# A change to a kernel

A Trainium2 kernel in raw Bass. Each change is traced through the code before it is run; then its result is given, and at the end why.

## The inputs

From the reference program:

~~~python
D_MODEL = 1024
BATCH = 1
SEQ = 256
DEPTH = 2
FOX_HEADS = 8
FOX_HEAD_DIM = 64
FOX_WIDTH = FOX_HEADS * FOX_HEAD_DIM
MLA_HEADS = 8
MLA_NOPE_DIM = 64
MLA_ROPE_DIM = 32
MLA_V_DIM = 64
MLA_WIDTH = MLA_HEADS * MLA_V_DIM
D_MIX = FOX_WIDTH + MLA_WIDTH
Q_LORA_RANK = 256
KV_LORA_RANK = 128
ROPE_THETA = 10000.0
IN_WIDTH = 3 * FOX_WIDTH + FOX_HEADS + Q_LORA_RANK + KV_LORA_RANK + MLA_ROPE_DIM
Q_BLOCK = 128
N_GROUPS = 8
EXPERTS_PER_GROUP = 4
N_EXPERTS = N_GROUPS * EXPERTS_PER_GROUP
TOP_K_IN_GROUP = 2
D_EXPERT = 256
EXPERT_BLOCK = 128
NORM_EPS = 1e-6
MIX_WIDTH = D_MODEL // 2
RET_HEAD_DIM = 128
RET_HEADS = MIX_WIDTH // RET_HEAD_DIM
RET_CHUNK = 128
ROPE_BASE = 10000.0
RWKV_HEAD_DIM = 64
RWKV_HEADS = MIX_WIDTH // RWKV_HEAD_DIM
DECAY_LORA = 64
AAA_LORA = 64
GATE_LORA = 128
CONV_WIDTH = 3
N_BRANCHES = 3
RET_COLS = 4 * MIX_WIDTH
RWKV_COLS = 3 * MIX_WIDTH + DECAY_LORA + AAA_LORA + GATE_LORA
CONV_COLS = 3 * MIX_WIDTH
N_GROUPS_2 = 4
TOP_K = 2
def setup_inputs(seed=0):
    out = dict(first_inputs(seed))
    for name, value in second_inputs(seed + 1).items():
        if name != "x":
            out[name + "_2"] = value
    return out
def setup_inputs(seed=0):
    import zlib
    import numpy as np
    out = dict(_drawn_inputs(seed))
    spreads = {}
    factors = {'q_norm': 2.889,
     'norm1_g_2': 3.206,
     'norm2_g_2': 3.994,
     'final_norm_g_2': 8.601,
     'b_ada_2': 2.672,
     'b_gate_2': 8.0,
     'ret_gn_g_2': 8.0,
     'rwkv_k_k_2': 17.804,
     'rwkv_gn_g_2': 29.979,
     'b_router_group_2': 22.755,
     'b_router_expert_2': 7.081}
    for name, (base, spread) in spreads.items():
        noise = np.random.default_rng([zlib.crc32(name.encode()), seed]).standard_normal(out[name].shape)
        drawn = base * np.exp(spread * noise) if base else spread * noise
        out[name] = __import__('jax').numpy.asarray(drawn.astype(out[name].dtype))
    for name, factor in factors.items():
        out[name] = (out[name] * factor).astype(out[name].dtype)
    return out
~~~

## The kernel

This version passes the check below. Parts that the changes do not touch are left out, as marked.

~~~python
from contextlib import ExitStack
import numpy as np
import concourse.bass as bass
from concourse import mybir
F32 = mybir.dt.float32
I32 = mybir.dt.int32
ALU = mybir.AluOpType
ACT = mybir.ActivationFunctionType
AX = mybir.AxisListType.X
P = 128
L = 2
T = 256
TT = T // P
D = 1024
KT = D // P
HEADS = 8
HD = 64
# ... lines 18 to 24 left out
MW = 512
MT = MW // P
RH = 4
CH = 32
NCH = P // CH
# ... lines 30 to 35 left out
def constants():
    p = np.arange(P)
    cols = []
    def put(name, a):
        a = np.asarray(a, np.float32).reshape(P, -1)
        at = sum(c.shape[1] for c in cols)
# ... lines 42 to 90 left out
def build(nc, dram, out):
    ctx = ExitStack()
    with ctx:
# ... lines 94 to 96 left out
        def sem(name):
            s = owners[-1].enter_context(nc.semaphore(name))
            layer_sems.append(s)
            return s
        def step(eng, s):
            count = [0]
            def run(ins):
                count[0] += 1
                ins.then_inc(s, 1)
                eng.wait_ge(s, count[0])
            return run
# ... lines 108 to 124 left out
        pc = sb("pc", [P, MT, TT * NCH])
        bank = [ctx.enter_context(nc.psum_tensor(f"bank{i}", [P, 512], F32)) for i in range(8)]
        def K(name, n=P):
            a, b = CONST[name]
            return cst[0:n, a:b]
# ... lines 130 to 138 left out
        def ar(at, *shape, n=P):
            size = int(np.prod(shape))
            v = arena[0:n, at:at + size]
            if len(shape) == 2:
                v = v.rearrange("p (a b) -> p a b", a=shape[0])
            if len(shape) == 3:
                v = v.rearrange("p (a b c) -> p a b c", a=shape[0], b=shape[1])
            return v
# ... lines 147 to 152 left out
        def load(sp, n, src, width=SLOT):
# ... lines 154 to 156 left out
        def load_early(sp, n, src, width=SLOT):
# ... lines 158 to 192 left out
        def setup():
            in_loaded, x_loaded, c_loaded = sem("in_loaded"), sem("x_loaded"), sem("c_loaded")
            sums = norm_sems("n1a0")
            s_dve = sem("setup_dve")
# ... lines 197 to 205 left out
            with nc.Block() as block:
                @block.sync
                def _(sp):
                    sp.dma_start(cst[:], dram["consts"]).then_inc(in_loaded, 16)
                    sp.dma_start(hT[:], dram["x"]).then_inc(x_loaded, 16)
                    sp.dma_start(vecg[:], dram["vecg"]).then_inc(in_loaded, 16)
                    sp.dma_start(pos_i[:, 0:TT], dram["positions"]).then_inc(in_loaded, 16)
                    sp.dma_start(pos_i[:, TT:2 * TT], dram["positions_2"]).then_inc(in_loaded, 16)
                    sp.dma_start(c_all, dram["c_row"]).then_inc(c_loaded, 16)
                    vectors_early(sp, 1, 0, 0)
                    for n, (src, width) in enumerate(first_chunks(1, 0)[0:4]):
                        load(sp, n, src, width)
                @block.vector
                def _(dve):
# ... lines 220 to 228 left out
                    flat, flat2 = ang.rearrange("p a b c -> p (a b c)"), ang2.rearrange("p a b c -> p (a b c)")
# ... lines 230 to 247 left out
                def _(pe):
                    pe.wait_ge(in_loaded, 64)
                    norm_sums(pe, sums, bank[0])
                @block.scalar
                def _(act):
                    act.wait_ge(c_loaded, 16)
                    nc.scalar.activation(c_all, c_all, ACT.Silu)
                    act.wait_ge(x_loaded, 16)
                    norm_squares(act, sums, bank[0], known=True)
                    act.wait_ge(angles, 1)
                    for w, tab in enumerate((rope_tab, ret_tab)):
                        nc.scalar.activation(tab[:, 0], ang2[:, w, :, 0:half[w]], ACT.Sin)
                        nc.scalar.activation(tab[:, 1], ang[:, w, :, 0:half[w]], ACT.Sin)
# ... lines 261 to 313 left out
                def _(sp):
                    for i in range(ADA_P1):
                        ada_load(sp, ada, 0, ADA_P1 * l + i, i, places)
                    if l == 0:
                        for n in range(4, 6):
                            load(sp, n, *first_chunks(1, 0)[n])
                    for n in range(MOE1, MOE1 + 4):
                        load(sp, n, moe1_chunk(l, n))
# ... lines 322 to 346 left out
                def _(act):
                    for b in (0, 2, 4, 6):
                        act.wait_ge(w_used(), b // 2 + 1)
                        nc.scalar.copy(dests[b], bank[b][:, 0:REST if b == 6 else 512])
                @block.vector
                def _(dve):
                    dve.wait_ge(sets[turn[0]]["vec_in"], 48)
                    norm_scale(dve, scaled, V1("attn_norm"), xnT)
                    for b in (1, 3, 5, 7):
                        if b < 7:
                            for i in ((0, 1), (2,), (3,))[b // 2]:
                                ada_dots(dve, ada, 0, ADA_P1 * l + i, i, places, c_all)
                        dve.wait_ge(w_used(), b // 2 + 1)
                        nc.vector.tensor_copy(dests[b], bank[b][:, 0:REST if b == 7 else 512])
# ... lines 361 to 366 left out
        def latents():
            sq_ready, ms_ready, root_ready, lat_ready, turned, lat_T, q_ready, kv_ready, kv_ready2, q_in_sbuf, forget_e, forget_l = (
                sem(f"lat_{n}") for n in ("sq", "ms", "root", "lat", "turned", "T", "q", "kv", "kv2", "qsb", "fe", "fl"))
            s_dve = sem("lat_dve")
# ... lines 371 to 445 left out
        def turn_qk():
            turned = sem("qk_turned")
            with nc.Block() as block:
                @block.tensor
                def _(pe):
                    for b in range(8):
                        src = (qS, kS)[b // 4]
                        for i in range(2):
                            for t in range(TT):
                                last = nc.tensor.transpose(bank[b][0:QKD, T * i + P * t:T * i + P * t + P], src[:, t, 2 * (b % 4) + i, :], K("ident"))
                        last.then_inc(turned, 1)
# ... lines 457 to 461 left out
                def _(act):
                    to_sbuf(act, nc.scalar.copy, (0, 2, 4, 6))
                @block.vector
                def _(dve):
                    to_sbuf(dve, nc.vector.tensor_copy, (1, 3, 5, 7))
        def attention():
# ... lines 468 to 471 left out
            s_dve = sem("att_dve")
# ... lines 473 to 487 left out
            with nc.Block() as block:
# ... lines 489 to 509 left out
                            last = nc.tensor.transpose(bank[2 + h % 2][:, P * i:P * i + P], zb[h % 3][:, P * i:P * i + P], K("ident"))
# ... lines 511 to 526 left out
                def _(dve):
# ... lines 528 to 535 left out
                    def softmax(h):
# ... lines 537 to 540 left out
                        nc.vector.scalar_tensor_tensor(z, score_bank[h % 4][:, 0:COLS], scale[h // HEADS], K("causal"), ALU.mult, ALU.add).then_inc(z_ready, 1)
# ... lines 542 to 566 left out
                def _(act):
# ... lines 568 to 572 left out
                    def to_sbuf(h):
# ... lines 574 to 576 left out
                        nc.scalar.copy(pT[h % 2], bank[2 + h % 2][:, 0:COLS]).then_inc(pT_ready, 1)
# ... lines 578 to 582 left out
        def head_rms_out(l, ada):
            sq_ready, sums_ready, log_ready, rstd_ready, mix_ready, proj_ready = (
                sem(f"mix_{n}") for n in ("sq", "sums", "log", "rstd", "ready", "proj"))
# ... lines 586 to 590 left out
            with nc.Block() as block:
                @block.sync
                def _(sp):
                    for i in range(ADA_HEADS):
                        ada_load(sp, ada, 0, L * ADA_P1 + ADA_HEADS * l + i, ADA_P1 + i, places)
                    for n in range(MOE1 + 4, MOE1 + 6):
                        load(sp, n, moe1_chunk(l, n))
                @block.scalar
                def _(act):
                    nc.scalar.preload_act_table_set("natural_log_exp_and_others")
                    for b in range(4):
                        act.wait_ge(sums_ready, b + 1)
                        nc.scalar.activation(heads[:, 2 * b:2 * b + 2, :], bank[b][:, :].rearrange("p (a t) -> p a t", a=2), ACT.Ln, scale=1.0 / HD, bias=EPS).then_inc(log_ready, 1)
                        act.wait_ge(log_ready, b + 1)
                        nc.scalar.activation(heads[:, 2 * b:2 * b + 2, :], heads[:, 2 * b:2 * b + 2, :], ACT.Exp, scale=-0.5).then_inc(rstd_ready, 1)
                    norm_squares(act, norms, bank[0])
                @block.tensor
                def _(pe):
                    for b in range(4):
                        pe.wait_ge(sq_ready, b + 1)
                        nc.tensor.matmul(bank[b][:, :], K("blk64"), heads[:, 2 * b:2 * b + 2, :], start=True, stop=True).then_inc(sums_ready, 1)
# ... lines 612 to 626 left out
                def _(dve):
# ... lines 628 to 633 left out
                    for n in range(4, 6):
                        for i in range(4):
# ... lines 636 to 643 left out
                            nc.vector.tensor_tensor(hT[:, j, :], hT[:, j, :], out_bank(j)[:, 0:T], ALU.add).then_inc(norms[0], 1)
# ... lines 645 to 648 left out
        rT, kT, vT = (ar(4096 + 1024 * i, MT, T) for i in range(3))
        lowT = ar(7168, 2, T)
        convT = [ar(7680 + 1024 * i, MT, T) for i in range(3)]
        y_ret, y_rwkv, y_conv = (ar(10752 + 1024 * i, MT, T) for i in range(3))
# ... lines 653 to 673 left out
        def project2(l):
            s_dve = sem("p2_dve")
            before = ar(13824, 14, T)
            mu, cw = V2("rwkv_mu_2"), V2("conv_w_2")
            taken = [sem("p2_act_taken"), sem("p2_dve_taken")]
            scaled, shifted = sem("n2a_scaled"), sem("n2a_shifted")
# ... lines 680 to 690 left out
            with nc.Block() as block:
                @block.sync
                def _(sp):
                    for n in range(RING, MERGE + RING):
                        load2(sp, l, n)
                @block.tensor
                def _(pe):
                    for i, (n, d, width) in enumerate(loads):
# ... lines 699 to 702 left out
                        if i >= 8:
                            pe.wait_ge(taken[i % 2], (i - 8) // 2 + 1)
# ... lines 705 to 708 left out
                        else:
                            w = chunk(n, KT, 2 * P if n == LORA else MW)
                            for j in range(2):
                                for k in range(KT):
                                    if i == 0 and j == 0:
                                        pe.wait_ge(shifted, k + 1)
                                    col = P * (j + 2 * (not first))
# ... lines 716 to 718 left out
                def take(eng, copy, i):
                    eng.wait_ge(w_used(), loads[i][0] + 1)
                    copy(loads[i][1], bank[i % 8][:, 0:loads[i][2]]).then_inc(taken[i % 2], 1)
                @block.scalar
                def _(act):
                    norm_shift(act, scaled, shifted, mod[:, 0:8])
                    for i in range(0, len(loads), 2):
                        take(act, nc.scalar.copy, i)
                @block.vector
                def _(dve):
                    then = step(dve, s_dve)
                    def taken_up_to(n):
                        dve.wait_ge(taken[0], (n + 1) // 2)
                        dve.wait_ge(taken[1], n // 2)
                    def convolve():
# ... lines 734 to 739 left out
                        for d in (1, 2):
                            for j in range(MT):
                                col = (2 - d) * MT + j
# ... lines 743 to 775 left out
        def retention(l):
            turned, qk_ready, s_ready, st_ready, o_ready, o_taken = (sem(f"ret_{n}") for n in ("turned", "qk", "s", "st", "o", "taken"))
            tr = [ar(7680 + 512 * i, RH, P) for i in range(5)]
            st = [ar(13824 + 512 * i, RH, P) for i in range(2)]
            state = ar(14848, RH, P)
            with nc.Block() as block:
                @block.scalar
                def _(act):
                    nc.scalar.activation(sgT, sgT, ACT.Silu)
                @block.vector
                def _(dve):
                    for i in range(5):
                        dve.wait_ge(turned, i + 1)
                        nc.vector.tensor_copy(tr[i], bank[i][:, :]).then_inc(qk_ready, 1)
                    dve.wait_ge(s_ready, 1)
                    nc.vector.tensor_copy(state, bank[7][:, :]).then_inc(st_ready, 1)
                    for t in range(TT):
                        dve.wait_ge(s_ready, t + 2)
                        nc.vector.tensor_tensor(st[t], bank[5 + t][:, :], K("ret_in"), ALU.mult).then_inc(st_ready, 1)
# ... lines 795 to 798 left out
                def _(pe):
                    srcs = [qt[:, 0, :], qt[:, 1, :], kt_[:, 0, :], kt_[:, 1, :], qd.rearrange("p h d -> p (h d)")]
                    for i, x in enumerate(srcs):
                        for h in range(RH):
                            last = nc.tensor.transpose(bank[i][:, P * h:P * h + P], x[:, P * h:P * h + P], K("ident"))
                        last.then_inc(turned, 1)
# ... lines 805 to 821 left out
        def head_norm(tag, y, sq, sums, n, eps, gain, finish):
            mean_ready, flat, sq_ready, var_ready, log_ready, rstd_ready = (sem(f"{tag}_{x}") for x in ("mean", "flat", "sq", "var", "log", "rstd"))
            s_dve = sem(f"{tag}_dve")
            with nc.Block() as block:
                @block.tensor
                def _(pe):
                    for i in range(2):
                        nc.tensor.matmul(bank[i][:, :], K(sums), y[:, 2 * i:2 * i + 2, :], start=True, stop=True).then_inc(mean_ready, 1)
                    for i in range(2):
                        pe.wait_ge(sq_ready, i + 1)
                        nc.tensor.matmul(bank[2 + i][:, :], K(sums), sq[:, 2 * i:2 * i + 2, :], start=True, stop=True).then_inc(var_ready, 1)
                @block.scalar
                def _(act):
                    nc.scalar.preload_act_table_set("natural_log_exp_and_others")
                    for i in range(2):
                        act.wait_ge(flat, i + 1)
                        nc.scalar.activation(sq[:, 2 * i:2 * i + 2, :], y[:, 2 * i:2 * i + 2, :], ACT.Square).then_inc(sq_ready, 1)
                    for i in range(2):
                        act.wait_ge(var_ready, i + 1)
                        nc.scalar.activation(sq[:, 2 * i:2 * i + 2, :], bank[2 + i][:, :].rearrange("p (a t) -> p a t", a=2), ACT.Ln, scale=1.0 / n, bias=eps).then_inc(log_ready, 1)
                        act.wait_ge(log_ready, i + 1)
                        nc.scalar.activation(sq[:, 2 * i:2 * i + 2, :], sq[:, 2 * i:2 * i + 2, :], ACT.Exp, scale=-0.5).then_inc(rstd_ready, 1)
                @block.vector
                def _(dve):
                    then = step(dve, s_dve)
                    for i in range(2):
                        dve.wait_ge(mean_ready, i + 1)
                        nc.vector.scalar_tensor_tensor(y[:, 2 * i:2 * i + 2, :], bank[i][:, :].rearrange("p (a t) -> p a t", a=2), -1.0 / n,
                                                       y[:, 2 * i:2 * i + 2, :], ALU.mult, ALU.add).then_inc(flat, 1)
                    for j in range(MT):
                        dve.wait_ge(rstd_ready, j // 2 + 1)
                        last = nc.vector.scalar_tensor_tensor(y[:, j, :], y[:, j, :], gain[:, j:j + 1], sq[:, j, :], ALU.mult, ALU.mult)
                    then(last)
                    finish(then)
        wT, aT, gT = (ar(7680 + 1024 * i, MT, T) for i in range(3))
        khT, ktT, cumT, icumT, exT = ar(0, MT, T), ar(1024, MT, T), ar(2048, MT, T), ar(3072, MT, T), ar(13824, MT, T)
# ... lines 858 to 864 stand in the diff
            low_ready, lora_ready, s_ready, a_ready, kk_ready, sq_ready, ss_ready, ms_ready, log_ready, kn_ready, cum_ready, ex_in, rk_ready, rk_sum = (
                sem(f"wkv_{n}") for n in ("low", "lora", "s", "a", "kk", "sq", "ss", "ms", "log", "kn", "cum", "exin", "rk", "rksum"))
            s_dve = sem("wkv_dve")
            sumT, sq = y_rwkv, ar(16896, MT, T)
            rkT = wT
            decay = float(np.exp(-0.5))
            inner = ar(14848, MT, T)
            flat = lambda x: x.rearrange("p j t -> p (j t)")
            by_tile = lambda x: x.rearrange("p j (t s) -> p j t s", t=TT)
            with nc.Block() as block:
                @block.scalar
                def _(act):
                    nc.scalar.preload_act_table(ACT.Sigmoid)
# ... lines 878 to 881 left out
                    for j in range(MT):
                        act.wait_ge(lora_ready, 1)
                        nc.scalar.activation(wT[:, j, :], bank[j // 2][:, T * (j % 2):T * (j % 2) + T], ACT.Sigmoid, bias=V2("rwkv_w0_2")[:, j:j + 1]).then_inc(s_ready, 1)
                    for j in range(MT):
# ... lines 886 to 902 left out
                def _(pe):
# ... lines 904 to 910 left out
                    for i in range(2):
                        nc.tensor.matmul(bank[6 + i][:, :], K("blk64"), sq[:, 2 * i:2 * i + 2, :], start=True, stop=True).then_inc(ss_ready, 1)
                    pe.wait_ge(rk_ready, 1)
                    for i in range(2):
                        nc.tensor.matmul(bank[6 + i][:, :], K("blk64"), rkT[:, 2 * i:2 * i + 2, :], start=True, stop=True).then_inc(rk_sum, 1)
                @block.vector
                def _(dve):
# ... lines 918 to 921 left out
                    then(nc.vector.tensor_copy(inner, K("inner").unsqueeze(1).broadcast_to([P, MT, T])))
# ... lines 923 to 925 left out
                    dve.wait_ge(s_ready, MT)
                    nc.vector.tensor_tensor_scan(flat(sumT), flat(inner), flat(wT), 0.0, ALU.mult, ALU.add).then_inc(ex_in, 1)
                    dve.wait_ge(ex_in, 1)
                    nc.vector.tensor_tensor(exT, sumT, wT, ALU.subtract).then_inc(ex_in, 1)
                    for j in range(MT):
                        dve.wait_ge(a_ready, j + 1)
                        last = nc.vector.tensor_scalar(ktT[:, j, :], aT[:, j, :], -1.0, V2("rwkv_k_a_2")[:, j:j + 1], ALU.add, ALU.mult)
                    then(last)
                    then(nc.vector.scalar_tensor_tensor(ktT, ktT, 1.0, kT, ALU.add, ALU.mult))
                    dve.wait_ge(ex_in, 2)
                    for j in range(MT):
# ... lines 937 to 939 left out
                    then(nc.vector.tensor_tensor(khT, khT, sq, ALU.mult))
                    then(nc.vector.tensor_tensor(aT, aT, khT, ALU.mult))
                    dve.wait_ge(cum_ready, 1)
                    nc.vector.tensor_copy(pc[:], cumT.rearrange("p j (c s) -> p j c s", s=CH)[:, :, :, CH - 1])
                    then(nc.vector.tensor_tensor(qrT[:, :, :, 1, :], by_tile(rT), by_tile(cumT), ALU.mult))
                    dve.wait_ge(cum_ready, 2)
                    nc.vector.tensor_tensor(qrT[:, :, :, 0, :], by_tile(exT), by_tile(khT), ALU.mult)
                    dve.wait_ge(cum_ready, 3)
                    nc.vector.tensor_tensor(bT, aT, icumT, ALU.mult)
                    nc.vector.tensor_tensor(kdT, ktT, icumT, ALU.mult)
                    for i in range(2):
                        dve.wait_ge(rk_sum, i + 1)
# ... lines 952 to 968 stand in the diff
                            copy(X[:, 4 * t:4 * t + 4, 0:P], bank[b][:, :].rearrange("p (q d) -> p q d", q=4))
                        else:
                            copy(srcs[i][1][:, t, :], bank[b][:, :])
                @block.scalar
                def _(act):
                    take(act, nc.scalar.copy, 0)
# ... lines 975 to 980 stand in the diff
            s_dve = sem("sol_dve")
            M1, M2 = ar(6144, 4, 2 * P), ar(13824, 4, 2 * P)
            Lm = ar(7168, 4, P)
            powers = [ar(13824, 2, 512), ar(16896, 2, 512)]
            masks = cst[:, CONST["before"][0]:CONST["upto"][1]]
            groups = [(t, h) for t in range(TT) for h in (0, 4)]
            def part(x, h):
                return x[HD * (h % 2):HD * (h % 2) + HD]
            with nc.Block() as block:
                @block.tensor
                def _(pe):
                    for g, (t, h0) in enumerate(groups):
# ... lines 993 to 995 left out
                        for x, b0 in ((kdT, 0), (bT, 2)):
                            for i in range(4):
                                h = h0 + i
                                last = nc.tensor.matmul(bank[b0 + i % 2][:, T * (i // 2):T * (i // 2) + T], part(x, h)[:, h // 2, P * t:P * t + P],
                                                        part(qrT, h)[:, h // 2, t, :, :], start=True, stop=True)
                            last.then_inc(mats, 1)
                        for i in range(4):
                            h = h0 + i
                            last = nc.tensor.matmul(bank[(4, 7)[i % 2]][:, P * (i // 2):P * (i // 2) + P], part(qrT, h)[:, h // 2, t, 0, :], part(bT, h)[:, h // 2, P * t:P * t + P],
# ... lines 1005 to 1007 left out
                        for i in range(4):
                            h = h0 + i
                            nc.tensor.matmul(bank[5][:, HD * i:HD * i + HD], M2[:, i, 0:P], Vtok[:, t, HD * h:HD * h + HD], start=True, stop=True)
# ... lines 1011 to 1043 left out
                def _(act):
                    for g in range(len(groups)):
                        for i in range(7):
                            act.wait_ge(sq_done, 7 * g + i + 1)
                            r, which = (i // 2, i % 2) if i < 6 else (3, 1)
                            nc.scalar.copy(powers[r % 2][:, which, :], bank[2 * (r % 2) + which][:, :]).then_inc(pow_ready, 1)
                @block.vector
                def _(dve):
                    for g, (t, h0) in enumerate(groups):
                        xs = X[:, 4 * t + h0 // 2:4 * t + h0 // 2 + 2, :]
                        ys = y_rwkv[:, h0 // 2:h0 // 2 + 2, P * t:P * t + P]
                        pair = masks.unsqueeze(1).broadcast_to([P, 2, 2 * P])
                        for m, dst in enumerate((M2, M1)):
                            dve.wait_ge(mats, 3 * g + m + 1)
                            for i in range(2):
                                nc.vector.tensor_tensor(dst[:, i:4:2, :], bank[2 * m + i][:, :].rearrange("p (a s) -> p a s", a=2), pair,
                                                        ALU.mult).then_inc(masked, 1)
                        dve.wait_ge(mats, 3 * g + 3)
                        for i in range(2):
                            nc.vector.tensor_tensor(Lm[:, i:4:2, :], bank[(4, 7)[i]][:, 0:T].rearrange("p (a s) -> p a s", a=2),
                                                    K("after").unsqueeze(1).broadcast_to([P, 2, P]), ALU.mult).then_inc(masked, 1)
                        dve.wait_ge(akv_ready, g + 1)
                        nc.vector.tensor_copy(xs[:, :, P:2 * P], bank[5][:, 0:2 * P].rearrange("p (q d) -> p q d", q=2)).then_inc(x_ready, 1)
                        nc.vector.tensor_copy(ys, bank[6][:, 0:T].rearrange("p (a s) -> p a s", a=2)).then_inc(y_set, 1)
                        for r in range(5):
                            dve.wait_ge(x_prod, 5 * g + r + 1)
                            px = bank[5][:, :].rearrange("p (q s) -> p q s", q=2)
                            if r == 0:
                                last = nc.vector.tensor_tensor(xs, xs, px, ALU.subtract)
                            elif r < 4:
                                last = nc.vector.tensor_tensor(xs, xs, px, ALU.add)
                            else:
                                last = nc.vector.scalar_tensor_tensor(xs, px, -1.0, xs, ALU.mult, ALU.subtract)
                            last.then_inc(x_ready, 1)
                        dve.wait_ge(fin_ready, g + 1)
                        dve.wait_ge(y_set, g + 1)
                        rs = qrT[:, h0 // 2:h0 // 2 + 2, t, 1, :]
# ... lines 1081 to 1157 stand in the diff
            ys = (y_ret, y_rwkv, y_conv)
            ada, c_in, c_ready = ada_sems(), sem("mrg_c"), sem("mrg_cready")
            ahead = l + 1 < L
            places, c_raw, c_now = (512, 4608), ar(8704, D), ar(9728, D)
            sg = ar(13824, 4, T)
            tmp = ar(0, 2, T)
            with nc.Block() as block:
                @block.sync
                def _(sp):
                    if ahead:
                        sp.dma_start(c_raw, dram["c_row"]).then_inc(c_in, 16)
                    for n in range(MERGE + RING, OUT2 + RING):
                        if ahead:
                            i = n - MERGE - RING
                            ada_load(sp, ada, l + 1, i, i, places)
                        load2(sp, l, n)
                    if ahead:
                        for i in range(OUT2 - MERGE, ADA_CHUNKS):
                            ada_load(sp, ada, l + 1, i, i, places)
                @block.tensor
                def _(pe):
                    for i in range(3):
                        n = MERGE + 3 * i
                        for d in range(KT):
# ... lines 1182 to 1184 left out
                            if m >= 8:
                                pe.wait_ge(taken, m - 7)
                            w = chunk(n + d // 4, KT, MW)
# ... lines 1188 to 1198 left out
                def _(act):
# ... lines 1200 to 1202 left out
                    for i in range(3):
                        for d in range(KT):
# ... lines 1205 to 1209 left out
                            if m >= 4:
                                act.wait_ge(taken, m - 3)
                            nc.scalar.activation(sg[:, m % 4, :], bank[m % 8][:, 0:T], ACT.Sigmoid, bias=V2("b_gate_2")[:, m:m + 1]).then_inc(gate_ready, 1)
                @block.vector
                def _(dve):
# ... lines 1215 to 1218 left out
                    for m in range(3 * KT):
# ... lines 1220 to 1224 left out
                        if m < KT:
                            nc.vector.tensor_tensor(merged[:, d, :], sg[:, m % 4, :], bank[m % 8][:, T:2 * T], ALU.mult).then_inc(taken, 1)
                        else:
                            nc.vector.tensor_tensor(tmp[:, m % 2, :], sg[:, m % 4, :], bank[m % 8][:, T:2 * T], ALU.mult).then_inc(taken, 1)
                            dve.wait_ge(taken, m + 1)
                            then(nc.vector.tensor_tensor(merged[:, d, :], merged[:, d, :], tmp[:, m % 2, :], ALU.add))
        def project_out2(l):
            proj_ready = sem("o2_proj")
            out_bank = lambda d: bank[(0, 1, 2, 3, 5, 6, 7, 0)[d]]
            norms = norm_sems("n2b")
            with nc.Block() as block:
                @block.sync
                def _(sp):
                    for n in range(MOE2 + 4, MOE2 + RING):
                        load2(sp, l, n)
# ... lines 1240 to 1253 left out
                def _(act):
                    norm_squares(act, norms, bank[4])
                @block.vector
                def _(dve):
                    for d in range(KT):
                        if d % 4 < 3:
                            dve.wait_ge(proj_ready, d // 4 * 3 + d % 4 + 1)
                        else:
                            dve.wait_ge(w_used(), OUT2 + d // 4 + 1)
                        nc.vector.scalar_tensor_tensor(hT[:, d, :], out_bank(d)[:, 0:T], mod[:, 16 + d:17 + d], hT[:, d, :], ALU.mult, ALU.add).then_inc(norms[0], 1)
                    norm_rstd(dve, norms)
# ... lines 1265 to 1272 left out
        QUAD = 4
# ... lines 1274 to 1286 left out
        def moe(tag, feed, n0, f, wr, ng, bias_row, gain, shift, gate_col, after):
# ... lines 1288 to 1293 left out
            logits_ready, gs_ready, ge_ready, zs_ready, ze_ready, tok_turned, tok_taken, sel_ready, rank_ready, tables_ready = (
                sem(f"{tag}_{n}") for n in ("logits", "gs", "ge", "zs", "ze", "turned", "ttaken", "sel", "rank", "tables"))
            s_dve = sem(f"{tag}_dve")
            scaled, lgT_ready, lg_turned = (sem(f"{tag}_{n}") for n in ("scaled", "lgT", "lgturned"))
            shifted = sem(f"{tag}_shifted") if shift is not None else scaled
            norms = norm_sems("nx")
            onehot_ready, low_gathered, high_gathered, low_taken, high_taken, silu_ready, hid_made, hid_turned, hidT_ready, gw_ready, gw_turned, gwT_ready, y1_done, y1_taken, y0_taken, sum_ready = (
                sem(f"{tag}_{n}") for n in ("onehot", "xlow", "xhigh", "xlowtaken", "xhightaken", "silu", "hid", "hidturned", "hidT", "gw", "gwturned", "gwT", "y1", "y1taken", "y0taken", "sum"))
            at = 13572
            lg = ar(at, TT, nr)
            lgT = ar(at + 1000, T, n=nr)
            gs, ge, pen = (ar(at + 100 + 16 * i, TT, ng) for i in range(3))
# ... lines 1306 to 1322 left out
            def used(eng, it, n):
                eng.wait_ge(w_used(), it * per_turn + (n0 + n + 1))
            def rows(e):
                return slice(WIN * e, WIN * e + WIN)
            with nc.Block() as block:
# ... lines 1328 to 1358 left out
                def _(pe):
# ... lines 1360 to 1362 left out
                                last = nc.tensor.transpose(bank[(6, 7, 4, 5)[2 * t + i]][:, P * k:P * k + P], xnT[:, 4 * i + k, P * t:P * t + P], K("ident"))
# ... lines 1364 to 1377 left out
                        last = nc.tensor.transpose(bank[5][:, nr * t:nr * t + nr], lgT[:, P * t:P * t + P], K("ident", nr)[:, 0:nr])
                    last.then_inc(lg_turned, 1)
                    pe.wait_ge(s_dve, 1)
# ... lines 1381 to 1406 left out
                    def item(it, more, first_item=False):
# ... lines 1408 to 1418 left out
                        for o, first in ((gate_bank, 0),) if shared else ((gate_bank, 0), (up_bank, QUAD)):
                            if first:
                                pe.wait_ge(y0_taken, it + 1)
                            for k in range(KT):
# ... lines 1423 to 1425 left out
                                for e in range(QUAD):
                                    at = MW * (QUAD * (k % 2) + e)
# ... lines 1428 to 1438 left out
                            last = nc.tensor.transpose(gate_bank[:, P * j:P * j + P], hid[:, P * j:P * j + P], K("ident"))
# ... lines 1440 to 1442 left out
                            last = nc.tensor.transpose(y0_bank[:, P * t:P * t + P], gw[:, t, :], K("ident"))
# ... lines 1444 to 1446 left out
                        for j in range(ft):
                            n = n_gu + j
                            here(n)
                            for half, o in ((1, y1_bank), (0, y0_bank)):
                                for e in range(QUAD):
                                    at = D * e + MW * half
# ... lines 1453 to 1467 left out
                def _(act):
                    def take_token(i):
                        act.wait_ge(tok_turned, i + 1)
                        nc.scalar.copy(xtok[:, i // 2, MW * (i % 2):MW * (i % 2) + MW], bank[(6, 7, 4, 5)[i]][:, :]).then_inc(tok_taken, 1)
                    def take_low():
                        return nc.scalar.copy(Xw[:, 0:4, :], gather_banks[0][:, :].rearrange("p (d s) -> p d s", d=4)).then_inc(low_taken, 1)
# ... lines 1474 to 1476 left out
                    nc.scalar.copy(lgT, bank[4][0:nr, 0:T]).then_inc(lgT_ready, 1)
# ... lines 1478 to 1480 left out
                    act.wait_ge(gs_ready, 1)
                    nc.scalar.activation(ge, gs, ACT.Exp).then_inc(ge_ready, 1)
# ... lines 1483 to 1488 left out
                    nc.scalar.copy(spare[:, 0:1], K("zeros")).then_inc(y1_taken, 1)
# ... lines 1490 to 1492 left out
                    def item(it, more):
# ... lines 1494 to 1499 left out
                        nc.scalar.copy(hidT[:, 0:ft, :], gate_bank[:, 0:f].rearrange("p (j s) -> p j s", j=ft)).then_inc(hidT_ready, 1)
                        act.wait_ge(y1_done, it + 1)
                        nc.scalar.copy(Yw[:, MW:D], y1_bank[:, :]).then_inc(y1_taken, 1)
# ... lines 1503 to 1510 left out
                def _(pool):
                    nc.gpsimd.memset(gate_tab[:, NE * TT:(NQ + 1) * QUAD * TT], 0.0)
                    nc.gpsimd.memset(gwT, 0.0)
                    nc.gpsimd.memset(Yw, 0.0).then_inc(gwT_ready, 1)
                @block.vector
                def _(dve):
                    then = step(dve, s_dve)
                    def slots_of(ranks):
                        return nc.vector.tensor_tensor(onehot.rearrange("p t (e s) -> p t e s", e=QUAD), iota.unsqueeze(1).unsqueeze(1).broadcast_to([P, TT, QUAD, WIN]),
                                                       ranks.rearrange("p (t e) -> p t e", t=TT).unsqueeze(3).broadcast_to([P, TT, QUAD, WIN]), ALU.is_equal).then_inc(onehot_ready, 1)
                    def weigh(gates):
                        return nc.vector.tensor_tensor(gw.rearrange("p t (e s) -> p t e s", e=QUAD), onehot.rearrange("p t (e s) -> p t e s", e=QUAD),
                                                       gates.rearrange("p (t e) -> p t e", t=TT).unsqueeze(3).broadcast_to([P, TT, QUAD, WIN]), ALU.mult).then_inc(gw_ready, 1)
# ... lines 1524 to 1532 left out
                    nc.vector.tensor_tensor(gs, g, gtop.broadcast_to([P, TT, ng]), ALU.subtract).then_inc(gs_ready, 1)
                    dve.wait_ge(gs_ready, 1)
# ... lines 1535 to 1539 left out
                    nc.vector.tensor_tensor(sel, z, v8[:, :, 1:2].broadcast_to([P, TT, NE]), ALU.is_ge).then_inc(sel_ready, 1)
                    nc.vector.tensor_tensor(zs, z, v8[:, :, 0:1].broadcast_to([P, TT, NE]), ALU.subtract).then_inc(zs_ready, 1)
# ... lines 1542 to 1624 left out
                def _(sp):
                    for a, b in zip(firsts, lasts):
                        sp.sem_clear(range(a, b + 1))
# ... lines 1628 to 1632 left out
                def _(act):
                    norm_squares(act, norms, bank[0])
                @block.tensor
                def _(pe):
                    norm_sums(pe, norms, bank[0])
                @block.vector
                def _(dve):
                    norm_scale(dve, norms[0], VG("final_norm"), hT)
                    norm_rstd(dve, norms)
# ... lines 1642 to 1645 left out
                def _(dve):
                    norm_scale(dve, scaled, VG("final_norm_g_2"), hT)
                @block.sync
                def _(sp):
                    for i in range(4):
                        sp.wait_ge(scaled, 2 * i + 2)
                        sp.dma_start(out[:, 2 * i:2 * i + 2, :], hT[:, 2 * i:2 * i + 2, :]).then_inc(stored, 16)
                    sp.wait_ge(stored, 64)
# ... lines 1654 to 1745 left out
~~~

## The check

Each version is built for the chip and then run in the instruction-level simulator with its race detector on. The run must end, and the outputs must be finite and agree with the reference within bounds. A version can fail by a data race, a semaphore race, a deadlock, NaN or inf, wrong values, a read of memory that it has not written, or a refusal by the build. The simulator fills memory that was never written with NaN and refuses most reads of bytes that still belong to an earlier tile.

## Change 1, to the kernel above

~~~diff
--- before.py
+++ after.py
@@ -858,7 +858,8 @@
         qrT = ar(14848, MT * TT * 2, P).rearrange("p (j t i) s -> p j t i s", j=MT, t=TT)
         bT, kdT = aT, ktT
         bonus = cumT
-        Vtok, Ktok, Btok = ar(0, TT, MW), ar(3072, TT, MW), ar(7680, TT, MW)
+        Vtok, Ktok, Btok = ar(0, TT, MW), ar(13824, TT, MW), ar(6144, TT, MW)
+        k_end, b_end = ar(3072, MT, T), ar(7680, MT, T)
         X = ar(4096, TT * 4, 2 * P)
         X5 = X.rearrange("p q (w i d) -> p q w i d", w=2, i=2)
         def rwkv_inputs():
@@ -952,17 +953,16 @@
                         nc.vector.tensor_tensor(bonus[:, 2 * i:2 * i + 2, :], vT[:, 2 * i:2 * i + 2, :], bank[6 + i][:, :].rearrange("p (a t) -> p a t", a=2), ALU.mult)
         def rwkv_turn():
             turned = sem("wkvt_turned")
-            srcs = [(lambda j, t: qrT[:, j, t, 0, :], None), (lambda j, t: vT[:, j, P * t:P * t + P], Vtok),
-                    (lambda j, t: kdT[:, j, P * t:P * t + P], Ktok), (lambda j, t: bT[:, j, P * t:P * t + P], Btok)]
+            srcs = [(lambda j, t: qrT[:, j, t, 0, :], None), (lambda j, t: vT[:, j, P * t:P * t + P], Vtok)]
             with nc.Block() as block:
                 @block.tensor
                 def _(pe):
-                    for b in range(8):
+                    for b in range(4):
                         for j in range(MT):
                             last = nc.tensor.transpose(bank[b][:, P * j:P * j + P], srcs[b // 2][0](j, b % 2), K("ident"))
                         last.then_inc(turned, 1)
                 def take(eng, copy, t):
-                    for i in range(4):
+                    for i in range(2):
                         b = 2 * i + t
                         eng.wait_ge(turned, b + 1)
                         if i == 0:
@@ -975,6 +975,12 @@
                 @block.vector
                 def _(dve):
                     take(dve, nc.vector.tensor_copy, 1)
+                @block.gpsimd
+                def _(pool):
+                    by_chunk = lambda x: x.rearrange("p j (c s) -> p j c s", s=CH)
+                    ends = pc[:].unsqueeze(3).broadcast_to([P, MT, TT * NCH, CH])
+                    nc.gpsimd.tensor_tensor(by_chunk(b_end), by_chunk(bT), ends, ALU.mult)
+                    nc.gpsimd.tensor_tensor(by_chunk(k_end), by_chunk(kdT), ends, ALU.mult)
         def rwkv_solve():
             mats, masked, akv_ready, x_ready, sq_done, pow_ready, x_prod, fin_ready, fin_taken, y_set = (
                 sem(f"sol_{n}") for n in ("mats", "masked", "akv", "x", "sqr", "pow", "xprod", "fin", "taken", "yset"))
@@ -1081,77 +1087,123 @@
                         nc.vector.tensor_tensor(rs, rs, bank[6][:, 0:T].rearrange("p (a s) -> p a s", a=2), ALU.add).then_inc(fin_taken, 1)
                         nc.vector.tensor_tensor(ys, ys, bank[7][:, 0:T].rearrange("p (a s) -> p a s", a=2), ALU.add).then_inc(fin_taken, 1)
         def rwkv_chain():
-            gh_ready, gh_taken, next_ready, state_ready, y_ready, y_taken = (
-                sem(f"chn_{n}") for n in ("gh", "taken", "next", "state", "y", "ytaken"))
-            s_dve = sem("chn_dve")
-            half_at = ((13824, 16896), (8704, 1024))
-            G, H = ([ar(half_at[f][i], 2 * NCH, P).rearrange("p (q c) s -> p q c s", q=2) for f in range(2)] for i in range(2))
-            S = [qrT[:, :, i, 0, :] for i in range(2)]
-            y_bank, s_bank = bank[6], bank[7]
+            NN = TT * NCH
+            turned, tok_ready, g_ready, g_copied, gs_ready, next_ready, state_ready, y_ready, eye_ready, diag_ready = (
+                sem(f"chn_{n}") for n in ("turned", "tok", "g", "gcopied", "gs", "next", "state", "y", "eye", "diag"))
+            Gs = [ar(at, NCH, 4, HD) for at in (16896, 8704)]
+            diag = ar(7680, NCH, 4, HD)
+            eye = ar(7168, HD)
+            S = [None] + [ar(at, 4, HD) for at in (1024, 1280, 1536, 1792, 3072, 3328, 3584)]
+            def rows_of(n):
+                return slice(CH * (n % NCH), CH * (n % NCH) + CH)
+            def head(h):
+                return slice(HD * h, HD * h + HD)
+            def g_out(n, q, h):
+                at = 256 * (n // NCH) + HD * q
+                return bank[4 + n % NCH][head(h), at:at + HD]
+            def s_out(n, q, h):
+                at = 256 * (n // NCH) + HD * q
+                return bank[n % NCH][head(h), at:at + HD]
             with nc.Block() as block:
                 @block.tensor
                 def _(pe):
-                    def products(t, f):
-                        for q in (2 * f, 2 * f + 1):
-                            at, col, u = 2 * P * (q % 2), slice(P * q, P * q + P), 4 * t + q
-                            bands = [(bank[4 * f + c], slice(CH * c, CH * c + CH)) for c in range(NCH)]
-                            for o, r in bands:
-                                nc.tensor.matmul(o[:, at:at + P], X[r, u, 0:P], Btok[r, t, col], start=True, stop=True)
-                            for o, r in bands:
-                                nc.tensor.matmul(o[:, at + P:at + 2 * P], Ktok[r, t, col], Vtok[r, t, col], start=True, stop=False)
-                            for o, r in bands:
-                                last = nc.tensor.matmul(o[:, at + P:at + 2 * P], Btok[r, t, col], X[r, u, P:2 * P], start=False, stop=True)
-                        last.then_inc(gh_ready, 1)
-                    def chain(t):
-                        pe.wait_ge(gh_taken, 2 * t + 2)
-                        for c in range(NCH):
-                            n = NCH * t + c
-                            pe.wait_ge(state_ready, n + 1)
-                            for q in range(4):
-                                last = nc.tensor.matmul(s_bank[:, P * q:P * q + P], G[q // 2][:, q % 2, c, :], S[n % 2][:, q, :], start=True, stop=True)
-                            last.then_inc(next_ready, 1)
-                            if n:
-                                pe.wait_ge(y_taken, n)
-                            for q in range(4):
-                                last = nc.tensor.matmul(y_bank[:, CH * q:CH * q + CH], S[n % 2][:, q, :], qrT[:, q, t, 1, CH * c:CH * c + CH], start=True, stop=True)
+                    def transition(ns):
+                        for q in range(4):
+                            for n in ns:
+                                t, r = n // NCH, rows_of(n)
+                                for h in range(2):
+                                    last = nc.tensor.matmul(g_out(n, q, h), X[r, 4 * t + q, head(h)], Btok[r, t, P * q + HD * h:P * q + HD * h + HD],
+                                                            start=True, stop=True)
+                        last.then_inc(g_ready, 1)
+                    def entry(ns):
+                        for q in range(4):
+                            for n in ns:
+                                t, r = n // NCH, rows_of(n)
+                                for h in range(2):
+                                    col = slice(P * q + HD * h, P * q + HD * h + HD)
+                                    nc.tensor.matmul(s_out(n, q, h), Ktok[r, t, col], Vtok[r, t, col], start=n < NCH and q == 0, stop=False, skip_group_check=True)
+                            for n in ns:
+                                t, r = n // NCH, rows_of(n)
+                                for h in range(2):
+                                    col = slice(P * q + HD * h, P * q + HD * h + HD)
+                                    last = nc.tensor.matmul(s_out(n, q, h), Btok[r, t, col], X[r, 4 * t + q, P + HD * h:P + HD * h + HD], start=False, stop=n == 0, skip_group_check=True)
+                        return last
+                    def outputs(n):
+                        t, c = n // NCH, n % NCH
+                        for q in range(4):
+                            for h in range(2):
+                                last = nc.tensor.matmul(bank[4 + t][head(h), P * q + CH * c:P * q + CH * c + CH], S[n][head(h), q, :],
+                                                        qrT[head(h), q, t, 1, CH * c:CH * c + CH], start=True, stop=True)
+                        if c == NCH - 1:
                             last.then_inc(y_ready, 1)
-                    products(0, 0)
-                    products(0, 1)
-                    pe.wait_ge(gh_taken, 1)
-                    products(1, 0)
-                    chain(0)
-                    pe.wait_ge(state_ready, NCH + 1)
-                    pe.wait_ge(y_taken, NCH)
-                    products(1, 1)
-                    chain(1)
+                    for i in range(4):
+                        src, t = (b_end, b_end, k_end, k_end)[i], i % 2
+                        for j in range(MT):
+                            last = nc.tensor.transpose(bank[i][:, P * j:P * j + P], src[:, j, P * t:P * t + P], K("ident"))
+                        last.then_inc(turned, 1)
+                    pe.wait_ge(tok_ready, 2)
+                    transition(range(NCH))
+                    pe.wait_ge(tok_ready, 4)
+                    entry(range(NCH)).then_inc(next_ready, 1)
+                    pe.wait_ge(gs_ready, 1)
+                    transition(range(NCH, NN))
+                    for n in range(1, NN - 1):
+                        t, c = n // NCH, n % NCH
+                        pe.wait_ge(state_ready, n)
+                        if t:
+                            pe.wait_ge(gs_ready, 2)
+                        for q in range(4):
+                            for h in range(2):
+                                last = nc.tensor.matmul(s_out(n, q, h), Gs[t][head(h), c, q, :], S[n][head(h), q, :], start=False, stop=True, skip_group_check=True)
+                        last.then_inc(next_ready, 1)
+                        if n + 3 < NN - 1:
+                            entry([n + 3])
+                        if n == 1:
+                            pe.wait_ge(g_copied, NCH)
+                        outputs(n)
+                    pe.wait_ge(state_ready, NN - 1)
+                    outputs(NN - 1)
+                @block.gpsimd
+                def _(pool):
+                    nc.gpsimd.tensor_tensor(eye, K("ident")[:, 0:HD], K("ident")[:, HD:P], ALU.add).then_inc(eye_ready, 1)
+                    pool.wait_ge(eye_ready, 1)
+                    for t, d in enumerate((Gs[0], diag)):
+                        if t:
+                            pool.wait_ge(turned, 2)
+                        ends = pc[:, :, NCH * t:NCH * t + NCH].rearrange("p q c -> p c q").unsqueeze(3).broadcast_to([P, NCH, 4, HD])
+                        nc.gpsimd.tensor_tensor(d, eye.unsqueeze(1).unsqueeze(1).broadcast_to([P, NCH, 4, HD]), ends, ALU.mult).then_inc(diag_ready, 1)
+                    pool.wait_ge(diag_ready, 2)
+                    pool.wait_ge(g_copied, NCH)
+                    nc.gpsimd.tensor_tensor(Gs[1], Gs[1], diag, ALU.add).then_inc(gs_ready, 1)
+                def to_tokens(eng, copy, t):
+                    for i, dst in ((t, Btok), (2 + t, Ktok)):
+                        eng.wait_ge(turned, i + 1)
+                        copy(dst[:, t, :], bank[i][:, :]).then_inc(tok_ready, 1)
+                @block.scalar
+                def _(act):
+                    to_tokens(act, nc.scalar.copy, 1)
+                    act.wait_ge(g_ready, 2)
+                    for c in range(NCH):
+                        nc.scalar.copy(Gs[1][:, c, :, :], bank[4 + c][:, 256:512].rearrange("p (q m) -> p q m", q=4)).then_inc(g_copied, 1)
                 @block.vector
                 def _(dve):
-                    then = step(dve, s_dve)
-                    nc.vector.memset(S[0], 0.0).then_inc(state_ready, 1)
-                    blocks = K("blk64").unsqueeze(1).broadcast_to([P, 2, P])
-                    for t in range(TT):
-                        if t:
-                            dve.wait_ge(state_ready, NCH * t + 1)
-                        for f in range(2):
-                            dve.wait_ge(gh_ready, 2 * t + f + 1)
-                            for c in range(NCH):
-                                o = bank[4 * f + c][:, :].rearrange("p (q k s) -> p q k s", q=2, k=2)
-                                nc.vector.tensor_tensor(G[f][:, :, c, :], o[:, :, 0, :], blocks, ALU.mult)
-                                last = nc.vector.tensor_tensor(H[f][:, :, c, :], o[:, :, 1, :], blocks, ALU.mult)
-                            then(last)
-                            nc.vector.tensor_tensor(H[f], H[f], pc[:, 2 * f:2 * f + 2, NCH * t:NCH * t + NCH].unsqueeze(3).broadcast_to([P, 2, NCH, P]), ALU.mult)
-                            flat = G[f].rearrange("p q c s -> p (q c) s")
-                            nc.vector.tensor_tensor(flat, flat, K("ident").unsqueeze(1).broadcast_to([P, 2 * NCH, P]), ALU.add).then_inc(gh_taken, 1)
-                        dve.wait_ge(gh_taken, 2 * t + 2)
-                        for c in range(NCH):
-                            n = NCH * t + c
-                            dve.wait_ge(next_ready, n + 1)
-                            for q in range(4):
-                                last = nc.vector.scalar_tensor_tensor(S[(n + 1) % 2][:, q, :], s_bank[:, P * q:P * q + P], pc[:, q, n:n + 1], H[q // 2][:, q % 2, c, :], ALU.mult, ALU.add)
-                            last.then_inc(state_ready, 1)
-                            dve.wait_ge(y_ready, n + 1)
-                            ys = y_rwkv[:, :, P * t + CH * c:P * t + CH * c + CH]
-                            nc.vector.tensor_tensor(ys, ys, y_bank[:, 0:4 * CH].rearrange("p (q s) -> p q s", q=4), ALU.add).then_inc(y_taken, 1)
+                    to_tokens(dve, nc.vector.tensor_copy, 0)
+                    dve.wait_ge(g_ready, 1)
+                    dve.wait_ge(diag_ready, 1)
+                    for c in range(NCH):
+                        last = nc.vector.tensor_tensor(Gs[0][:, c, :, :], Gs[0][:, c, :, :], bank[4 + c][:, 0:256].rearrange("p (q m) -> p q m", q=4), ALU.add)
+                    last.then_inc(gs_ready, 1)
+                    for n in range(NN - 1):
+                        at = 256 * (n // NCH)
+                        dve.wait_ge(next_ready, n + 1)
+                        nc.vector.tensor_copy(S[n + 1], bank[n % NCH][:, at:at + 256].rearrange("p (q m) -> p q m", q=4)).then_inc(state_ready, 1)
+                        if n == NCH:
+                            dve.wait_ge(y_ready, 1)
+                            y = y_rwkv[:, :, CH:P]
+                            nc.vector.tensor_tensor(y, y, bank[4][:, :].rearrange("p (q s) -> p q s", q=4)[:, :, CH:P], ALU.add)
+                    dve.wait_ge(y_ready, 2)
+                    y = y_rwkv[:, :, P:T]
+                    nc.vector.tensor_tensor(y, y, bank[5][:, :].rearrange("p (q s) -> p q s", q=4), ALU.add)
         merged = ar(14848, KT, T)
         def merge(l):
             pair_ready, gate_ready, taken, s_dve = sem("mrg_pair"), sem("mrg_gate"), sem("mrg_taken"), sem("mrg_dve")
~~~

### Trace

1. The hunks, in order.
   - Hunk 1: `Ktok` moves to arena 13824..14848 and `Btok` to 6144..7168. New `k_end` takes 3072..4096 and `b_end` 7680..8704.
   - Hunk 2: `rwkv_turn` transposes only four banks (qrT slot 0 and vT), and `take` makes two copies per engine.
   - Hunk 3: a gpsimd block in `rwkv_turn` writes `b_end` and `k_end` from `bT`, `kdT` and `pc`.
   - Hunk 4: `rwkv_chain` is rewritten. `Gs` is at 16896 and 8704, `diag` at 7680, `eye` at 7168, and `S[1..7]` at 1024..2048 and 3072..3840. Banks 0-3 hold states and banks 4-7 hold transitions and outputs. There are ten semaphores, incremented by PE, Pool, ACT and DVE.

2. Does hunk 1 land on live data? `rwkv_solve` uses `M1` at 6144..7168, `Lm` at 7168..7680, `M2`/`powers` at 13824..14848 and 16896..17920, `X` at 4096..6144 and `Vtok` at 0..1024. `kdT` (1024) and `bT` (8704) are read there too. `b_end` (7680..8704) and `k_end` (3072..4096) meet none of these. `bonus` stays at 2048..3072. `Btok` and `Ktok` are now written only in `rwkv_chain`, after the solve's block. No overlap.

3. `rwkv_turn`: banks 0..3 give `turned` 1..4. `take` with t=0 waits for 1 and 3, and with t=1 for 2 and 4. These counts match. The Pool products read `bT`, `kdT` and `pc`, written in the previous block, and write the old rkT and icumT areas, which that block has finished with. Every Pool operand is in SBUF, so the rule that GpSimd has no PSUM access is kept. The views are `[P,4,8,32]`, and the broadcast of `pc[:].unsqueeze(3)` has the same shape.

4. The arithmetic of the rewrite. The old state was pc times (GᵀS + H), with pc indexed by output row. That row is the column of `Btok` and `Ktok`, so scaling them per chunk by `ends` gives the same factor. The identity becomes `eye * ends`, where the `eye` row p is 1 at column p mod 64, so `Gs` = XᵀB_end + diag(pc). Head blocks of 64 replace the `blk64` mask. The initial state is zero, so chunk 0 has no output and `S[0]` is `None`. The loop `range(1, NN - 1)` and the final `outputs(NN - 1)` use S[1]..S[7], which DVE writes for n=0..6. The values agree when the ordering holds.

5. PSUM accumulation. `entry(range(NCH))` starts with `start=n < NCH and q == 0`, once per head, and the heads fill quadrants 0-1 and 2-3. By the Trainium skill's PSUM page, that start clears the bits of the whole 2 KiB bank in those quadrants. The later q and the second half, columns 256..511 for n=4..6, therefore overwrite first and then add. At n=1 `entry([4])` writes bank 0, whose S[1] read is covered by `state_ready` 1. At n=3 `entry([6])` writes bank 2, covered by `state_ready` 3. This closes.

6. Do different row tiles meet in one bank? In `transition` and `entry`, chunk n reads token rows 32(n%4), and each such group of rows has its own bank. In the state product and `outputs`, head 0 uses rows 0..63 into partitions 0..63 and head 1 uses rows 64..127 into 64..127: one bank, different quadrants. The measured collision is stated for one bank × quadrant, so this arrangement is not shown to fail.

7. `diag` overwrites `b_end`, but only after `pool.wait_ge(turned, 2)`, when both b_end transposes are done. S[5..7] overwrite `k_end`, but DVE waits for `next_ready` 5 or more, which PE issues after its k_end transposes. `Gs[1]` replaces `bT`, whose last reader was the solve block. These close.

8. Counts on `gs_ready`: DVE adds 1 and Pool adds 1. Could Pool meet `pe.wait_ge(gs_ready, 1)`? Pool first waits for `g_copied` 4, ACT for `g_ready` 2, and PE reaches that increment only after its wait at 1. DVE's increment is therefore necessarily first. `turned`, `g_ready`, `next_ready` and `y_ready` come from PE alone, `g_copied` from ACT, `state_ready` from DVE, and `diag_ready` and `eye_ready` from Pool.

9. `tok_ready` has two incrementing engines. `for i, dst in ((t, Btok), (2 + t, Ktok))` ends in `.then_inc(tok_ready, 1)`. DVE calls it with t=0, so it does D0 (`Btok[:,0]`, after `turned` 1) and D2 (`Ktok[:,0]`, after `turned` 3). ACT calls it with t=1, so it does A1 (`Btok[:,1]`, after `turned` 2) and A3 (`Ktok[:,1]`, after `turned` 4). PE does `pe.wait_ge(tok_ready, 2)` and then `transition(range(NCH))`.

10. Which two increments meet that wait? PE issues all four transpose groups before the wait, so `turned` can reach 4 with no copy done. The value 2 can be {D0, A1}, {D0, D2} or {A1, A3}. Does any line force D0 among them? DVE and ACT do not wait on each other before these copies, and PE's earlier increments gate them only from below. With {A1, A3}, PE reads `Btok[r, 0, ...]` while D0 has not run. The Trainium skill describes the engines as independent processors that synchronize only through semaphores, so the usual earlier start of DVE is no order. The wait at 2 can be met by different increments, and one choice leaves the read of `Btok[:,0]` unordered.

11. The later `pe.wait_ge(tok_ready, 4)` needs all four increments, so `entry` is safe. The y side: DVE waits for `y_ready` 1 at n=4, after `outputs(3)`, then reads bank 4 columns CH:P while PE writes bank 5. `outputs(1)` into bank 4 follows `g_copied` 4. No cycle appears: PE's iteration n needs `state_ready` n, given by `next_ready` n, which is already incremented.

12. Weighing: layout, arithmetic, PSUM bits and the other semaphores hold. The fault is the partial wait on `tok_ready`, shared by DVE and ACT. It is present in the ordering on every schedule, even where timing would give correct numbers. The race detector is expected to report a semaphore race at `pe.wait_ge(tok_ready, 2)`. The data race on `Btok[:,0]` is the same defect under its other name and the second possibility.

Verdict before the run: it fails with a semaphore race (chance of passing: 8 in 100).

### Result

The version failed with a semaphore race.

~~~text
SemaphoreRace: PE (I-5845) waits for semaphore $130 chn_tok >= 2, which can be met by DVE (I-6162) (incremented it to 1), Activation (I-6151) (incremented it to 2) and also by DVE (I-6162) (incremented it to 1), DVE (I-6164) (incremented it to 3): on hardware the wait may pass after either.
~~~

## Trying a fix

Steps 9 and 10 found this fault. The `chn_tok >= 2` wait is PE's I-5845; DVE's I-6162 is D0, Activation's I-6151 is A1 and DVE's I-6164 is D2. Each copying engine needs its own count, so that PE can name D0.

~~~diff
--- before.py
+++ after.py
@@ -1089,6 +1089,7 @@
         def rwkv_chain():
             NN = TT * NCH
-            turned, tok_ready, g_ready, g_copied, gs_ready, next_ready, state_ready, y_ready, eye_ready, diag_ready = (
-                sem(f"chn_{n}") for n in ("turned", "tok", "g", "gcopied", "gs", "next", "state", "y", "eye", "diag"))
+            turned, g_ready, g_copied, gs_ready, next_ready, state_ready, y_ready, eye_ready, diag_ready = (
+                sem(f"chn_{n}") for n in ("turned", "g", "gcopied", "gs", "next", "state", "y", "eye", "diag"))
+            tok_ready = [sem("chn_tok_dve"), sem("chn_tok_act")]
             Gs = [ar(at, NCH, 4, HD) for at in (16896, 8704)]
             diag = ar(7680, NCH, 4, HD)
@@ -1142,7 +1143,8 @@
                             last = nc.tensor.transpose(bank[i][:, P * j:P * j + P], src[:, j, P * t:P * t + P], K("ident"))
                         last.then_inc(turned, 1)
-                    pe.wait_ge(tok_ready, 2)
+                    pe.wait_ge(tok_ready[0], 1)
                     transition(range(NCH))
-                    pe.wait_ge(tok_ready, 4)
+                    pe.wait_ge(tok_ready[0], 2)
+                    pe.wait_ge(tok_ready[1], 2)
                     entry(range(NCH)).then_inc(next_ready, 1)
                     pe.wait_ge(gs_ready, 1)
@@ -1179,5 +1181,5 @@
                     for i, dst in ((t, Btok), (2 + t, Ktok)):
                         eng.wait_ge(turned, i + 1)
-                        copy(dst[:, t, :], bank[i][:, :]).then_inc(tok_ready, 1)
+                        copy(dst[:, t, :], bank[i][:, :]).then_inc(tok_ready[t], 1)
                 @block.scalar
                 def _(act):
~~~

The first `transition` reads only `Btok[:, 0]`, and `tok_ready[0]` can reach 1 only by D0, since D2 follows it on DVE. The two waits for 2 cover all four copies before `entry` and the second `transition`. The two-engine `gs_ready` is safe, because Pool's increment is ordered after PE's wait for 1. One more semaphore is taken, likely within the budget. A fault hidden behind the first, in the PSUM accumulation or in numerical agreement, is the main risk. Chance of passing: 82 in 100.

The patched version passed the check.

The run confirms that giving `tok_ready` one semaphore per engine ends the race and that the check finds no second fault behind it. It was not run on a chip. The patch cures the fault: PE's first wait now names the copy of `Btok[:, 0]`, and the overlap is kept at the cost of one more semaphore. "Each copying engine needs its own count" says too much: `pe.wait_ge(tok_ready, 4)` before the first `transition` would also order the read.

## Why change 1 failed

The deciding rule is the check's own: a wait that different sets of increments can meet may pass after any of them. The harmful set here is Activation's two alone. PE would then read the wrong bytes, so the result on a chip can be wrong, since the skill says engines run in parallel and synchronize only through semaphores (not run). Before the change the copies into `Btok` and `Ktok` were made in `rwkv_turn`, in a block of its own before `rwkv_chain`, and PE took no partial count of them.

The trace in hindsight. The forecast before the first run was right. Steps 9 and 10 decided it, and the harmful choice of step 10 is one that the message does not print. Step 8's order for `gs_ready` recounts correctly, and the patched version, which keeps that semaphore shared by DVE and Pool, passes with it. Step 6 leaves different row tiles in one bank on different quadrants open for the chip; the patched version keeps those matmuls, and its simulator pass does not settle that.

To carry over. When a change lets two engines increment one semaphore, list every set of increments that can meet each wait below the full count. An increment that the wait leaves out is safe where it is ordered after the wait, or after the increments that the wait counted. Where it is ordered after neither, give each engine its own semaphore, wait for the full count, or add a wait that makes the order.
